# A change to a kernel

A Trainium2 kernel in raw Bass for eight cores. Each change is traced through the code before it is run; then its result is given, and at the end why.

## The inputs

From the reference program:

~~~python
D_MODEL = 1024
BATCH = 1
SEQ = 512
DEPTH = 1
MEM_LEN = 256
MEM_HEADS = 4
MEM_HEAD_DIM = D_MODEL // 8
RET_HEADS = 4
RET_QK_DIM = D_MODEL // 8
RET_V_DIM = D_MODEL // 4
RET_CHUNK = 128
ROPE_BASE = 10000.0
POOL_WINDOWS = (2, 4, 8, 16)
POOL_GROUP = D_MODEL // 8
POOL_WIDTH = POOL_GROUP * len(POOL_WINDOWS)
FFN_HIDDEN = 4 * D_MODEL
N_BRANCHES = 3
EPS = 1e-6
RET_QK_W = RET_HEADS * RET_QK_DIM
RET_V_W = RET_HEADS * RET_V_DIM
MEM_Q_W = MEM_HEADS * MEM_HEAD_DIM
COL_SIZES = (RET_QK_W, RET_QK_W, RET_V_W, RET_V_W, POOL_WIDTH, MEM_Q_W, N_BRANCHES * D_MODEL)
COL_SPLITS = tuple(int(s) for s in np.cumsum(COL_SIZES)[:-1])
IN_PROJ_W = int(sum(COL_SIZES))
kernel_name = "hybrid_retention_pool_memory_encoder"
_drawn_inputs = setup_inputs
def setup_inputs(seed: int = 0) -> dict:
    key = jax.random.key(seed)
    ks = jax.random.split(key, 20)
    f32 = jnp.float32
    def dense(k, shape, fan_in):
        return jax.random.normal(k, shape, f32) * (fan_in ** -0.5)
    base = 1.0 - 2.0 ** (-5.0 - jnp.arange(RET_HEADS, dtype=f32))
    base_logit = jnp.log(base) - jnp.log1p(-base)
    decay_logit = base_logit[None, None, :] + 0.05 * jax.random.normal(ks[3], (DEPTH, 2, RET_HEADS), f32)
    return {
        "x": jax.random.normal(ks[0], (BATCH, SEQ, D_MODEL), f32),
        "mem": jax.random.normal(ks[1], (BATCH, MEM_LEN, D_MODEL), f32),
        "w_in": dense(ks[2], (DEPTH, D_MODEL, IN_PROJ_W), D_MODEL),
        "ret_decay_logit": decay_logit,
        "w_ret_o": dense(ks[4], (DEPTH, RET_V_W, D_MODEL), RET_V_W),
        "w_pool_grp": dense(ks[5], (DEPTH, len(POOL_WINDOWS), POOL_GROUP, POOL_GROUP), POOL_GROUP),
        "pool_scale": 1.0 + 0.1 * jax.random.normal(ks[6], (DEPTH, POOL_WIDTH), f32),
        "w_pool_o": dense(ks[7], (DEPTH, POOL_WIDTH, D_MODEL), POOL_WIDTH),
        "w_mem_kv": dense(ks[8], (DEPTH, D_MODEL, 2 * MEM_Q_W), D_MODEL),
        "w_mem_o": dense(ks[9], (DEPTH, MEM_Q_W, D_MODEL), MEM_Q_W),
        "w_out": dense(ks[10], (DEPTH, D_MODEL, D_MODEL), D_MODEL),
        "w_ff1": dense(ks[11], (DEPTH, D_MODEL, FFN_HIDDEN), D_MODEL),
        "w_ff2": dense(ks[12], (DEPTH, FFN_HIDDEN, D_MODEL), FFN_HIDDEN),
        "norm1_g": 1.0 + 0.05 * jax.random.normal(ks[13], (DEPTH, D_MODEL), f32),
        "norm2_g": 1.0 + 0.05 * jax.random.normal(ks[14], (DEPTH, D_MODEL), f32),
        "mem_norm_g": 1.0 + 0.05 * jax.random.normal(ks[15], (D_MODEL,), f32),
        "final_norm_g": 1.0 + 0.05 * jax.random.normal(ks[16], (D_MODEL,), f32),
    }
def setup_inputs(seed=0):
    import zlib
    import numpy as np
    out = dict(_drawn_inputs(seed))
    spreads = {}
    factors = {'mem_norm_g': 8.0, 'pool_scale': 4.135, 'norm2_g': 3.112}
    for name, (base, spread) in spreads.items():
        noise = np.random.default_rng([zlib.crc32(name.encode()), seed]).standard_normal(out[name].shape)
        drawn = base * np.exp(spread * noise) if base else spread * noise
        out[name] = __import__('jax').numpy.asarray(drawn.astype(out[name].dtype))
    for name, factor in factors.items():
        out[name] = (out[name] * factor).astype(out[name].dtype)
    return out
~~~

## The kernel

This version passes the check below. Parts that the changes do not touch are left out, as marked.

~~~python
from contextlib import ExitStack
import numpy as np
import concourse.bass as bass
from concourse import mybir
FP32 = mybir.dt.float32
FP32R = mybir.dt.float32r
ALU = mybir.AluOpType
ACT = mybir.ActivationFunctionType
AX = mybir.AxisListType
CORES = 8
P = 128
D = 1024
S = 512
TOK = S // CORES
KD = D // P
TT = S // P
M = 256
MT = M // P
HEADS = 4
VD = 256
HALF = D // 2
POOL_WINDOWS = (2, 4, 8, 16)
HALO = max(POOL_WINDOWS) // 2
NEAR = TOK + 2 * HALO
OWN = slice(HALO, HALO + TOK)
HIDDEN = 4 * D
FF_GROUPS = HIDDEN // D
EPS = 1e-6
QK_SCALE = float(P) ** -0.5
BLOCK = 2048
RING = 10
CHUNKS = 3
KB = 1024
SBUF_BASE, SBUF_END = 16512, 229344
STAGES, BLOCKS = {}, 0
# ... lines 36 to 38 left out
    STAGES[_name] = (BLOCKS, _count)
    BLOCKS += _count
BANK_USES = ([f"xt{t}{c}" for t in range(TT) for c in range(2)] + [f"k{i}" for i in range(HEADS)]
             + ["qm", "gate_r", "qmT"] + [f"mt{t}{c}" for t in range(MT) for c in range(2)] + ["gate_p"]
             + [f"mk{i}" for i in range(HEADS)] + ["sT0", "sT1", "pool", "ms", "gate_m", "g"]
             + [f"G{q}" for q in range(4)] + ["eT", "mix", "vx", "vy", "yT"] + [f"am{q}" for q in range(4)]
             + ["o_pool", "retT", "ax", "ay", "o_ret", "attT", "o_mem0", "o_mem1", "mrgT0", "out0", "mrgT1", "out1", "x1T0",
# ... lines 46 to 48 left out
BANK_OF = {name: (n % 8, n // 8) for n, name in enumerate(BANK_USES)}
KEY_STAGES = ("k", "mk")
BY_BLOCKS = {"vx": "v", "vy": "v", "ax": "mv", "ay": "mv", "o_mem1": "o_mem", "out1": "out"}
KEY_BLOCKS = [n for stage in KEY_STAGES for n in range(STAGES[stage][0], sum(STAGES[stage]))]
def used_count(n):
    return n + 1 - sum(b <= n for b in KEY_BLOCKS)
def encoder_kernel(nc, x_rot, x_half, mem, stream, params, ident_d, cos_d, sin_d, dist_d, band_d, pair_d,
                   grp_d, gain_rows_d, sel_d, out):
    ctx = ExitStack()
    with ctx:
        top = [SBUF_BASE]
        def at(name, offset, width, dtype=FP32, parts=P):
            assert offset + 4 * width <= SBUF_END, name
            return nc.alloc_sbuf_tensor_at(name, [parts, width], dtype, offset=offset)
        def sb(name, width, dtype=FP32, parts=P):
            offset = -(-top[0] // 32) * 32
            top[0] = offset + 4 * width
            return at(name, offset, width, dtype, parts)
        def region(kb):
            here = [top[0]]
            top[0] += kb * KB
            end = top[0]
            def placed(name, width, dtype=FP32, parts=P):
                offset, here[0] = here[0], here[0] + 4 * width
                assert here[0] <= end, name
                return at(name, offset, width, dtype, parts)
            def again():
                here[0] = end - kb * KB
            return placed, again
        def sem(name):
            return ctx.enter_context(nc.semaphore(name))
        def tiles(t, width):
            return t[:, :].rearrange("p (k s) -> p k s", s=width)
        def r32(ap):
            return ap.bitcast(FP32)
        ring = [sb(f"ring{s}", BLOCK) for s in range(RING)]
        placed, again = region(16)
        x_nat = tiles(placed("x_nat", TT * D), D)
# ... lines 87 to 89 left out
        mem_hi, mem_lo = tiles(mr_hi, D), tiles(mr_lo, D)
# ... lines 91 to 93 left out
        row_hi, row_lo = tiles(hr_hi, D), tiles(hr_lo, D)
# ... lines 95 to 101 left out
        mem_nat = tiles(placed("mem_nat", MT * D), D)
# ... lines 103 to 107 left out
        GT = tiles(placed("GT", KD * 256), 256)
# ... lines 109 to 117 left out
        qm_nat = placed("qm_nat", S)
        q_swap, q_cos, q_sin = (placed(n, HEADS * TOK) for n in ("q_swap", "q_cos", "q_sin"))
        again()
        pool_nat, expo, scores = placed("pool_nat", S), placed("expo", S), placed("scores", 2 * S)
        mixT, swish, o_nat, att_nat = placed("mixT", 256), placed("swish", S), placed("o_nat", S), placed("att_nat", 256)
# ... lines 123 to 125 left out
        junk = placed("square_junk", D)
        again()
        decay = placed("decay", TT * HEADS * TOK)
# ... lines 129 to 132 left out
        ident, pair = sb("ident", P), sb("pair", P)
        par = sb("params", 3 * KD + 4 + 2 * HEADS)
        g1, g_mem, g2 = (par[:, KD * j:KD * (j + 1)] for j in range(3))
        pscale, logit = par[:, 3 * KD:3 * KD + 4], par[:, 3 * KD + 4:]
        tiny = sb
        ssq, msq, rms = tiny("ssq", 8), tiny("msq", 8), tiny("rms", 8)
        minus_half = tiny("minus_half", 8)
        lg_work, exp_abs, lg_z, lg_z2, log_g = (tiny(n, 8) for n in ("lg_work", "exp_abs", "lg_z", "lg_z2", "log_g"))
        row_max, row_sum, row_inv = tiny("row_max", 2), tiny("row_sum", 2), tiny("row_inv", 2)
        stats, moments = tiny("stats", 12), tiny("moments", 4)
# ... lines 143 to 145 left out
        bank = [ctx.enter_context(nc.psum_tensor(f"bank{b}", [P, S], FP32)) for b in range(8)]
        raw_in = [sem(f"raw_in{s}") for s in range(RING)]
        rows_in = [sem(f"rows_in{s}") for s in range(TT + MT)]
        params_in, ident_in, rope_in, dist_in = sem("params_in"), sem("ident_in"), sem("rope_in"), sem("dist_in")
# ... lines 150 to 154 left out
        scores_set, scores_rounded, rope_set = sem("scores_set"), sem("scores_rounded"), sem("rope_set")
        bank_full = [sem(f"bank_full{b}") for b in range(8)]
        bank_free = [sem(f"bank_free{b}") for b in range(8)]
        consts_set = sem("consts_set")
        squares_summed, msq_set, rms_set, normed = (sem(n) for n in ("squares_summed", "msq_set", "rms_set", "normed"))
        hT_ready, near_ready, memT_ready = sem("hT_ready"), sem("near_ready"), sem("memT_ready")
        logit_abs, logit_exp, log_decay_set, decay_set = (sem(n) for n in ("logit_abs", "logit_exp", "log_decay_set",
                                                                           "decay_set"))
        halves_swapped, sin_done, kT_ready = sem("halves_swapped"), sem("sin_done"), sem("kT_ready")
        qm_copied, q_swapped, q_sin_done, qT_ready = (sem(n) for n in ("qm_copied", "q_swapped", "q_sin_done",
                                                                       "qT_ready"))
# ... lines 166 to 168 left out
        pool_copied, mixT_ready, yT_ready = sem("pool_copied"), sem("mixT_ready"), sem("yT_ready")
        sig_set = sem("sig_set")
# ... lines 171 to 178 left out
        def psum(name):
            return bank[BANK_OF[name][0]]
        def free_sem(name):
            return bank_free[BANK_OF[name][0]]
        def full(name):
            stage = BY_BLOCKS.get(name, name)
            if stage in STAGES:
                first, count = STAGES[stage]
                return block_used, used_count(first + count - 1)
            if name[0] == "k":
                return keys_done, int(name[1]) + 1
            if name[:2] == "mk":
                return mem_keys_done, int(name[2]) + 1
            b = BANK_OF[name][0]
            counted = [u for u in BANK_USES if BANK_OF[u][0] == b and u not in STAGES and u not in BY_BLOCKS
                       and u[0] != "k" and u[:2] != "mk"]
            return bank_full[b], counted.index(name) + 1
        def by_gain(gain, k0, k1, width):
            return gain[:, k0:k1].unsqueeze(2).broadcast_to([P, k1 - k0, width])
        block = ctx.enter_context(nc.Block())
        @block.sync
        def _(sp):
            def load_blocks(stage):
                first, count = STAGES[stage]
                for n in range(first, first + count):
                    if n >= RING:
                        old = n - RING
                        if old in KEY_BLOCKS:
                            sp.wait_ge(chunks_split, 4 * (KEY_BLOCKS.index(old) + 1))
                        else:
                            sp.wait_ge(block_used, used_count(old))
                    whole = D if n == BLOCKS - 1 else BLOCK
                    sp.dma_start(ring[n % RING][:, 0:whole], stream[n][:, 0:whole]).then_inc(raw_in[n % RING], 16)
                    if whole < BLOCK:
                        sp.dma_start(ring[n % RING][:, whole:], stream[n][:, whole:]).then_inc(tail_in, 16)
            sp.dma_start(x_nat[:, 0, :], x_rot[0:P, :]).then_inc(rows_in[0], 16)
            sp.dma_start(ident[:, :], ident_d).then_inc(ident_in, 16)
            sp.dma_start(par[:, :], params).then_inc(params_in, 16)
            for t in range(1, TT):
                sp.dma_start(x_nat[:, t, :], x_rot[t * P:(t + 1) * P, :]).then_inc(rows_in[t], 16)
            load_blocks("k")
            sp.dma_start(dist[:, :], dist_d).then_inc(dist_in, 16)
            sp.dma_start(cos[0:P // 2, :], cos_d).then_inc(rope_in, 16)
            sp.dma_start(sin[P // 2:P, :], sin_d).then_inc(rope_in, 16)
            load_blocks("qm")
            for t in range(MT):
                sp.dma_start(mem_nat[:, t, :], mem[t * P:(t + 1) * P, :]).then_inc(rows_in[TT + t], 16)
            for dst, src in ((band[0:NEAR, :], band_d), (grp[:, :], grp_d), (pair[:, :], pair_d)):
                sp.dma_start(dst, src).then_inc(late_in, 16)
            for stage in list(STAGES)[2:]:
                if stage == "out":
                    sp.wait_ge(GT_ready, 4)
                    for dst, src in ((xh[:, :], x_half), (gain_rows[:, :], gain_rows_d), (sel[:, :], sel_d)):
                        sp.dma_start(dst, src).then_inc(final_in, 16)
                load_blocks(stage)
            for c in range(2):
                cols = slice(c * HALF // 2, (c + 1) * HALF // 2)
                sp.wait_ge(y_ready[c], 1)
                sp.dma_start(out[:, cols], y[:, cols]).then_inc(stored, 16)
            sp.wait_ge(stored, 32)
        LATE, FINAL = 3 * 16, 3 * 16
        def chunk_free(q):
            if q % KD == KD - 1:
                return keys_done, HEADS
            return chunk_used, q + 1 - q // KD
        @block.tensor
        def _(pe):
            def open_bank(name):
                b, uses = BANK_OF[name]
                if uses:
                    pe.wait_ge(bank_free[b], uses)
            def block_in(n):
                pe.wait_ge(raw_in[n % RING], 16 * (n // RING + 1))
                return ring[n % RING]
            def project(stage, lhs, blocks=None):
                first, count = STAGES[stage]
                dst = psum(stage)
                for b in range(count) if blocks is None else blocks:
                    if b == 0:
                        open_bank(stage)
                    w = block_in(first + b)
                    for kk in range(2):
                        k = 2 * b + kk
                        if first + b == BLOCKS - 1 and kk:
                            pe.wait_ge(tail_in, 16)
                        for half in range(2):
                            c = kk * D + half * HALF
                            last = pe.matmul(dst[half * TOK:(half + 1) * TOK, :], lhs(k), w[:, c:c + HALF],
                                             start=k == 0, stop=k == 2 * count - 1)
                    last.then_inc(block_used, 1)
# ... lines 269 to 285 left out
            def transpose_halves(name, src, first, tiles):
                open_bank(name)
                for c in range(tiles):
                    cols = slice((first + c) * P, (first + c + 1) * P)
                    last = pe.transpose(psum(name)[:, c * P:(c + 1) * P], src[:, cols], ident[:, :])
                last.then_inc(full(name)[0], 1)
            def halves_of(tile):
                return lambda j: tile[:, j * TOK:(j + 1) * TOK]
            def own(k):
                return hN[:, k, OWN]
            def three(dst, wh, wl, xh, xl, first, last):
                pe.matmul(dst, wh, xh, start=first, stop=False)
                pe.matmul(dst, wh, xl, start=False, stop=False)
                return pe.matmul(dst, wl, xh, start=False, stop=last)
            def keys(stage, x_hi, x_lo, width, done):
                for i in range(HEADS):
                    open_bank(f"{stage}{i}")
                for k in range(KD):
                    q = KEY_STAGES.index(stage) * KD + k
                    pe.wait_ge(chunks_split, q + 1)
                    for i in range(HEADS):
                        c = (q % CHUNKS) * S + i * P
                        last = three(psum(f"{stage}{i}")[:, 0:width], wk_hi[:, c:c + P], wk_lo[:, c:c + P],
                                     x_hi[:, k, :], x_lo[:, k, :], k == 0, k == KD - 1)
                        if k == KD - 1:
                            last.then_inc(done, 1)
                    if k < KD - 1:
                        last.then_inc(chunk_used, 1)
# ... lines 314 to 325 left out
                            last = pe.matmul(psum(uses[i])[half * TOK:(half + 1) * TOK, 0:width], lhs(k, head),
                                             w[:, c:c + width], start=k == 0, stop=k == KD - 1)
                    last.then_inc(block_used, 1)
            def turn_rows(kind, t, rows, s):
                pe.wait_ge(normed, s + 1)
                for c in range(2):
                    name = f"{kind}{t}{c}"
                    open_bank(name)
                    for j in range(4):
                        f = (4 * c + j) * P
                        last = pe.transpose(psum(name)[:, j * P:(j + 1) * P], rows[:, t, f:f + P], ident[:, :])
                    last.then_inc(full(name)[0], 1)
            pe.wait_ge(ident_in, 16)
            for t in range(TT):
                turn_rows("xt", t, x_nat, t)
            pe.wait_ge(hT_ready, 2 * TT)
            keys("k", hT_hi, hT_lo, S, keys_done)
            pe.wait_ge(near_ready, 1)
            project("qm", own)
            project("gate_r", own)
            pe.wait_ge(qm_copied, 1)
            transpose_halves("qmT", qm_nat, 0, 4)
            for t in range(MT):
                turn_rows("mt", t, mem_nat, TT + t)
            project("gate_p", own)
            pe.wait_ge(memT_ready, 2 * MT)
            keys("mk", memT_hi, memT_lo, M, mem_keys_done)
            pe.wait_ge(kT_ready, HEADS)
# ... lines 354 to 432 left out
            def am_head(k, head):
                c = (head % 2) * P + (head // 2) * TOK
                return amT[:, k, c:c + TOK]
# ... lines 436 to 442 left out
            def att_head(head):
                return attT[:, (head % 2) * P + (head // 2) * TOK:(head % 2) * P + (head // 2 + 1) * TOK]
            for part in range(2):
                project_part("o_mem", att_head, part)
            def turn_merged(part):
                pe.wait_ge(merged, part + 1)
                transpose_halves(f"mrgT{part}", sig["r"], 2 * part, 2)
# ... lines 450 to 467 left out
            def turn_hidden(g):
                pe.wait_ge(relu_set, g + 1)
                transpose_halves(f"hidT{g}", relu[g % 2], 0, 4)
# ... lines 471 to 483 left out
            def hidden(k):
                return halves_of(hidT[k // KD])(k % KD)
# ... lines 486 to 495 left out
            last.then_inc(full("norm_f")[0], 1)
        @block.scalar
        def _(act):
            def square_rows(s, rows):
                act.wait_ge(rows_in[s], 16)
                if s:
                    act.wait_ge(squares_summed, s)
                act.activation(junk[:, :], rows, ACT.Square, accum_out=ssq[:, s:s + 1]).then_inc(squares_summed, 1)
            def sigmoid(dst, name):
                act.wait_ge(*full(name))
                act.activation(dst[:, :], psum(name)[:, :], ACT.Sigmoid).then_inc(sig_set, 1)
            def round_turned(name, dst):
                act.wait_ge(*full(name))
                act.activation(dst, psum(name)[:, :].rearrange("p (k n) -> p k n", n=P), ACT.Copy)\
                    .then_inc(turned_rounded, 1)
            def round_x(t):
                for c in range(2):
                    round_turned(f"xt{t}{c}", hT_hi[:, 4 * c:4 * c + 4, t * P:(t + 1) * P])
            def round_chunk(q, gain):
                n, k = KEY_BLOCKS[q // 4], q % KD
                act.wait_ge(raw_in[n % RING], 16 * (n // RING + 1))
                if q >= CHUNKS:
                    act.wait_ge(*chunk_free(q - CHUNKS))
                act.activation(wk_hi[:, (q % CHUNKS) * S:(q % CHUNKS + 1) * S],
                               ring[n % RING][:, (q % 4) * S:(q % 4 + 1) * S], ACT.Copy, scale=gain[:, k:k + 1])\
                    .then_inc(chunk_rounded, 1)
            def round_rows(s, dst, src):
                act.wait_ge(normed, s + 1)
                act.activation(dst, src, ACT.Copy).then_inc(rows_rounded, 1)
            for t in range(TT):
                square_rows(t, x_nat[:, t, :])
                if t >= 2:
                    round_x(t - 2)
            round_x(2)
            act.wait_ge(params_in, 16)
            round_chunk(0, g1)
            round_x(3)
            for q in range(1, CHUNKS):
                round_chunk(q, g1)
            act.wait_ge(logit_abs, 1)
            act.activation(exp_abs[:, :], lg_work[:, :], ACT.Exp).then_inc(logit_exp, 1)
            for q in range(CHUNKS, 6):
                round_chunk(q, g1)
            half = P // 2
            act.wait_ge(rope_in, 32)
            act.activation(cos[half:P, :], cos[0:half, :], ACT.Copy).then_inc(rope_set, 1)
            act.activation(sin[0:half, :], sin[half:P, :], ACT.Copy, scale=-1.0).then_inc(rope_set, 1)
            for q in range(6, KD):
                round_chunk(q, g1)
            act.wait_ge(log_decay_set, 1)
            act.activation(decay[:, :], decay[:, :], ACT.Exp).then_inc(decay_set, 1)
            for i in range(HEADS):
                act.wait_ge(*full(f"k{i}"))
# ... lines 549 to 551 left out
                act.activation(dst[0:half, :], src[half:P, :], ACT.Copy)
                act.activation(dst[half:P, :], src[0:half, :], ACT.Copy).then_inc(halves_swapped, 1)
            act.wait_ge(keys_done, HEADS)
            act.wait_ge(near_ready, 1)
            for t in range(TT):
                round_rows(t, row_hi[:, t, :], x_nat[:, t, :])
            act.wait_ge(*full("qm"))
            act.activation(qm_nat[:, :], psum("qm")[:, :], ACT.Copy).then_inc(qm_copied, 1)
            act.wait_ge(qm_copied, 1)
            act.sem_inc(free_sem("qm"), 1)
            sigmoid(sig["r"], "gate_r")
            act.wait_ge(*full("qmT"))
            turned = psum("qmT")[:, :].rearrange("p (h c n) -> p h c n", c=2, n=TOK)
            swap = q_swap[:, :].rearrange("p (h n) -> p h n", n=TOK)
# ... lines 566 to 578 left out
            for i in range(HEADS):
                act.wait_ge(*full(f"mk{i}"))
                act.activation(mkT[:, i, :], psum(f"mk{i}")[:, 0:M], ACT.Copy).then_inc(mkT_ready, 1)
            for t in range(MT):
                round_rows(TT + t, mem_hi[:, t, :], mem_nat[:, t, :])
            for jj in range(2):
                act.wait_ge(scores_set, jj + 1)
                act.activation(sT_hi[:, jj * S:(jj + 1) * S], scores[:, jj * S:(jj + 1) * S], ACT.Copy)\
                    .then_inc(scores_rounded, 1)
            act.wait_ge(*full("pool"))
            act.activation(pool_nat[0:NEAR, :], psum("pool")[0:NEAR, :], ACT.Copy).then_inc(pool_copied, 1)
            act.wait_ge(max_set, 1)
            for i in range(2):
                act.activation(expo[:, i * M:(i + 1) * M], psum("ms")[:, i * M:(i + 1) * M], ACT.Exp,
# ... lines 593 to 596 left out
            act.wait_ge(*full("eT"))
            act.activation(aT_hi, psum("eT")[:, :], ACT.Copy).then_inc(expo_rounded, 1)
            act.wait_ge(*full("mix"))
            act.activation(mixT[:, :], psum("mix")[:, 0:4 * TOK], ACT.Copy).then_inc(mixT_ready, 1)
            act.wait_ge(*full("retT"))
            act.activation(retT[:, :], psum("retT")[:, :], ACT.Copy).then_inc(retT_ready, 1)
# ... lines 603 to 610 left out
            def square_hidden(g):
                act.wait_ge(*full(f"hidT{g}"))
                act.activation(hidT[g][:, :], psum(f"hidT{g}")[:, :], ACT.Square).then_inc(hidT_ready, 1)
# ... lines 614 to 626 left out
            act.wait_ge(x2_squared, 2)
            act.activation(y[:, HALF // 2:], x2g[:, HALF // 2:], ACT.Copy, scale=rms_f[:, 0:1]).then_inc(y_ready[1], 1)
        @block.vector
        def _(dve):
            steps = [0]
            def link(ins):
                ins.then_inc(vec_step, 1)
                steps[0] += 1
                dve.wait_ge(vec_step, steps[0])
            def mean_square(s):
                if s < TT:
                    dve.wait_ge(squares_summed, s + 1)
                dve.tensor_scalar(msq[:, s:s + 1], ssq[:, s:s + 1], 1.0 / D, EPS, ALU.mult, ALU.add)\
                    .then_inc(msq_set, 1)
            def norm_rows(s, rows):
                dve.wait_ge(rms_set, s + 1)
                dve.tensor_scalar(rows, rows, rms[:, s:s + 1], None, ALU.mult).then_inc(normed, 1)
            def gained(name, dst, gain, k0, k1, width):
                dve.wait_ge(*full(name))
                return dve.tensor_tensor(dst, psum(name)[:, 0:(k1 - k0) * width]
                                         .rearrange("p (k n) -> p k n", n=width),
                                         by_gain(gain, k0, k1, width), ALU.mult)
            def rest_of_turned(name, count, dst, hi):
                dve.wait_ge(turned_rounded, count)
                return dve.tensor_tensor(dst, psum(name)[:, :].rearrange("p (k n) -> p k n", n=P), r32(hi),
                                         ALU.subtract)
            def rest_of_x(t):
                for c in range(2):
                    name = f"xt{t}{c}"
                    tile = (slice(None), slice(4 * c, 4 * c + 4), slice(t * P, (t + 1) * P))
                    rest_of_turned(name, 2 * t + c + 1, hT_lo[tile], hT_hi[tile]).then_inc(free_sem(name), 1)
            def rest_of_chunk(q, gain):
                n, k, c = KEY_BLOCKS[q // 4], q % KD, slice((q % CHUNKS) * S, (q % CHUNKS + 1) * S)
                dve.wait_ge(chunk_rounded, q + 1)
                dve.scalar_tensor_tensor(out=wk_lo[:, c], in0=ring[n % RING][:, (q % 4) * S:(q % 4 + 1) * S],
                                         scalar=gain[:, k:k + 1], in1=r32(wk_hi[:, c]), op0=ALU.mult,
                                         op1=ALU.subtract).then_inc(chunks_split, 1)
            def rest_of_rows(s, dst, src, hi):
                dve.wait_ge(rows_rounded, s + 1)
                dve.tensor_tensor(dst, src, r32(hi), ALU.subtract).then_inc(rows_split, 1)
            dve.memset(ssq2[:, :], 0.0)
            dve.memset(ssq_f[:, :], 0.0)
            for t in range(TT):
                mean_square(t)
                norm_rows(t, x_nat[:, t, :])
                if t >= 2:
                    rest_of_x(t - 2)
            rest_of_x(2)
            dve.wait_ge(params_in, 16)
            rest_of_chunk(0, g1)
            rest_of_x(3)
            for t in range(TT):
                for c in range(2):
                    b, uses = BANK_OF[f"xt{t}{c}"]
                    dve.wait_ge(bank_free[b], uses + 1)
            dve.sem_inc(hT_ready, 2 * TT)
            for q in range(1, CHUNKS):
                rest_of_chunk(q, g1)
            link(dve.tensor_tensor(hN, r32(hT_hi[:, :, 0:NEAR]), r32(hT_lo[:, :, 0:NEAR]), ALU.add))
            dve.tensor_tensor(hN, hN, by_gain(g1, 0, KD, NEAR), ALU.mult).then_inc(near_ready, 1)
            dve.tensor_scalar(lg_work[:, :], logit, -1.0, None, ALU.mult).then_inc(vec_step, 1)
            steps[0] += 1
            dve.wait_ge(vec_step, steps[0])
# ... lines 690 to 704 left out
                rest_of_chunk(q, g1)
            dve.wait_ge(dist_in, 16)
            dve.wait_ge(squares_summed, TT)
            by_head = decay[:, :].rearrange("p (j h n) -> p j h n", h=HEADS, n=TOK)
            for i in range(HEADS):
                dve.tensor_scalar(far[:, :], dist[:, :], 0.0, log_g[:, i:i + 1], ALU.max, ALU.mult)
                link(dve.tensor_scalar(near[:, :], dist[:, :], 0.0, log_g[:, 4 + i:5 + i], ALU.min, ALU.mult))
# ... lines 712 to 716 left out
            for t in range(MT):
                s = TT + t
                dve.wait_ge(rows_in[s], 16)
                if t:
                    dve.wait_ge(msq_set, s)
                link(dve.scalar_tensor_tensor(out=mem_squares, in0=mem_nat[:, t, :], scalar=1.0, in1=mem_nat[:, t, :],
                                              op0=ALU.mult, op1=ALU.mult, accum_out=ssq[:, s:s + 1]))
                mean_square(s)
                norm_rows(s, mem_nat[:, t, :])
            dve.wait_ge(rope_set, 2)
            for i in range(HEADS):
# ... lines 728 to 732 left out
                dve.wait_ge(free_sem(name), BANK_OF[name][1] + 1)
                dve.wait_ge(sin_done, i + 1)
                dve.tensor_tensor(kT[:, i, :], k_cos[:, :], k_sin[i % 2][:, :], ALU.add).then_inc(kT_ready, 1)
            for t in range(TT):
                rest_of_rows(t, row_lo[:, t, :], x_nat[:, t, :], row_hi[:, t, :])
            dve.wait_ge(sig_set, 1)
            dve.sem_inc(free_sem("gate_r"), 1)
            dve.wait_ge(q_swapped, 1)
            turned = psum("qmT")[:, :].rearrange("p (h c n) -> p h c n", c=2, n=TOK)
            q_cos_h = q_cos[:, :].rearrange("p (h n) -> p h n", n=TOK)
            dve.tensor_tensor(q_cos_h, turned[:, :, 0, :], cos[:, OWN].unsqueeze(1).broadcast_to([P, HEADS, TOK]),
                              ALU.mult).then_inc(free_sem("qmT"), 1)
            dve.wait_ge(free_sem("qmT"), BANK_OF["qmT"][1] + 1)
            dve.wait_ge(q_sin_done, 1)
            dve.tensor_tensor(qT[:, :], q_cos[:, :], q_sin[:, :], ALU.add).then_inc(qT_ready, 1)
# ... lines 748 to 759 left out
            for t in range(MT):
                rest_of_rows(TT + t, mem_lo[:, t, :], mem_nat[:, t, :], mem_hi[:, t, :])
            dve.wait_ge(decay_set, 1)
            for jj in range(2):
                name = f"sT{jj}"
                dve.wait_ge(*full(name))
                dve.scalar_tensor_tensor(out=scores[:, jj * S:(jj + 1) * S], in0=psum(name)[:, :], scalar=QK_SCALE,
                                         in1=decay[:, jj * S:(jj + 1) * S], op0=ALU.mult, op1=ALU.mult)\
                    .then_inc(scores_set, 1)
            for jj in range(2):
                c = slice(jj * S, (jj + 1) * S)
                dve.wait_ge(scores_rounded, jj + 1)
                dve.tensor_tensor(sT_lo[:, c], scores[:, c], r32(sT_hi[:, c]), ALU.subtract).then_inc(sT_ready, 1)
            dve.wait_ge(sig_set, 2)
            dve.sem_inc(free_sem("gate_p"), 1)
            dve.wait_ge(mkT_ready, HEADS)
# ... lines 776 to 787 left out
            dve.reciprocal(row_inv[:, :], row_sum[:, :])
            def pair_of_tiles(name, dst, q, gain, ready):
                gained(name, dst[:, 2 * q:2 * q + 2, :], gain, 2 * q, 2 * q + 2, 256).then_inc(ready, 1)
                dve.wait_ge(ready, q + 1)
                dve.sem_inc(free_sem(name), 1)
            dve.wait_ge(sig_set, 3)
            dve.sem_inc(free_sem("gate_m"), 1)
            dve.wait_ge(sig_set, 4)
            dve.tensor_tensor(swish[:, :], swish[:, :], psum("g")[:, :], ALU.mult).then_inc(free_sem("g"), 1)
            dve.wait_ge(free_sem("g"), BANK_OF["g"][1] + 1)
            for q in range(4):
                pair_of_tiles(f"G{q}", GT, q, g1, GT_ready)
# ... lines 800 to 868 left out
            def relu_group(g):
                name = f"ff1_{g}"
                dve.wait_ge(*full(name))
                if g >= 2:
                    dve.wait_ge(*full(f"hidT{g - 2}"))
                dve.tensor_scalar(relu[g % 2][:, :], psum(name)[:, :], 0.0, None, ALU.max).then_inc(relu_set, 1)
                dve.wait_ge(relu_set, g + 1)
                dve.sem_inc(free_sem(name), 1)
# ... lines 877 to 903 left out
        def _(pool):
            pool.memset(minus_half[:, :], -0.5).then_inc(consts_set, 1)
            pool.wait_ge(consts_set, 1)
            def inv_sqrt(dst, src, width):
                return pool.tensor_tensor(dst, src, minus_half[:, 0:width], ALU.pow)
            for t in range(TT):
                pool.wait_ge(msq_set, t + 1)
                inv_sqrt(rms[:, t:t + 1], msq[:, t:t + 1], 1).then_inc(rms_set, 1)
            for s in range(TT, TT + MT):
                pool.wait_ge(msq_set, s + 1)
                inv_sqrt(rms[:, s:s + 1], msq[:, s:s + 1], 1).then_inc(rms_set, 1)
            pool.wait_ge(rope_set, 2)
            for i in range(HEADS):
                pool.wait_ge(halves_swapped, i + 1)
                if i >= 2:
                    pool.wait_ge(kT_ready, i - 1)
                pool.tensor_tensor(k_sin[i % 2][:, :], swapped[i % 2][:, :], sin[:, :], ALU.mult).then_inc(sin_done, 1)
            pool.wait_ge(q_swapped, 1)
            pool.tensor_tensor(q_sin[:, :].rearrange("p (h n) -> p h n", n=TOK),
                               q_swap[:, :].rearrange("p (h n) -> p h n", n=TOK),
                               sin[:, OWN].unsqueeze(1).broadcast_to([P, HEADS, TOK]), ALU.mult)\
                .then_inc(q_sin_done, 1)
            pool.wait_ge(var_set, 1)
            inv_sqrt(ret_rstd[:, :], ret_var[:, :], 2).then_inc(rstd_set, 1)
            pool.wait_ge(ms_f_set, 1)
            inv_sqrt(rms_f[:, :], ms_f[:, :], 2).then_inc(rms_f_set, 1)
def rotated_rows(core):
    return (np.arange(S) + core * TOK - HALO) % S
# ... lines 932 to 934 left out
    own = core * TOK + np.arange(TOK)
# ... lines 936 to 956 left out
def blocks_of(w):
    k, cols = w.shape[0] // P, w.shape[1]
    per = BLOCK // cols
    return w.reshape(k // per, per, P, cols).transpose(0, 2, 1, 3).reshape(k // per, P, BLOCK)
def by_halves(w):
    return w.reshape(-1, 2, KD // 2, P, w.shape[1]).transpose(0, 2, 1, 3, 4).reshape(w.shape)
def weight_stream(w_in, w_ret_o, w_pool_o, w_mem_kv, w_mem_o, w_out, w_ff1, w_ff2):
    w = w_in[0]
    q, k, v, g = w[:, 0:512], w[:, 512:1024], w[:, 1024:2048], w[:, 2048:3072]
    pool, mq, gates = w[:, 3072:3584], w[:, 3584:4096], w[:, 4096:]
    parts = {"k": k, "qm": np.concatenate([q, mq], axis=1), "gate_r": gates[:, 0:D], "gate_p": gates[:, D:2 * D],
             "gate_m": gates[:, 2 * D:], "mk": w_mem_kv[0][:, 0:512], "mv": w_mem_kv[0][:, 512:], "pool": pool,
             "g": g, "v": v, "o_pool": w_pool_o[0], "o_mem": w_mem_o[0], "o_ret": by_halves(w_ret_o[0]),
             "out": by_halves(w_out[0]), "ff2": by_halves(w_ff2[0])}
    for j in range(FF_GROUPS):
        parts[f"ff1_{j}"] = by_halves(w_ff1[0][:, j * D:(j + 1) * D])
    return np.ascontiguousarray(np.concatenate([blocks_of(parts[s]) for s in STAGES]))
def kernel(x, mem, w_in, ret_decay_logit, w_ret_o, w_pool_grp, pool_scale, w_pool_o, w_mem_kv, w_mem_o, w_out,
           w_ff1, w_ff2, norm1_g, norm2_g, mem_norm_g, final_norm_g):
    from concourse.bass_utils import run_bass_kernel_spmd
    def by_tile(gain):
        return gain.reshape(-1, P).T
    g2 = norm2_g[0].reshape(2, KD // 2, P).transpose(2, 1, 0).reshape(P, KD)
    params = np.ascontiguousarray(np.concatenate(
        [by_tile(norm1_g[0]), by_tile(mem_norm_g), g2, by_tile(pool_scale[0]),
         np.broadcast_to(ret_decay_logit[0].reshape(1, 2 * HEADS), (P, 2 * HEADS))], axis=1))
# ... lines 983 to 991 left out
        own = x[0, core * TOK:(core + 1) * TOK]
# ... lines 993 to 997 left out
    ap = {name: nc.dram_tensor(f"in_{name}", a.shape, FP32, kind="ExternalInput").ap()
          for name, a in in_maps[0].items()}
    out = nc.dram_tensor("out", (P, HALF), FP32, kind="ExternalOutput").ap()
# ... lines 1001 to 1005 left out
    rows = [result.results[c]["out"].reshape(2, TOK, HALF).transpose(1, 0, 2).reshape(TOK, D) for c in range(CORES)]
    return np.concatenate(rows)[None]
~~~

## The check

Each version is built for the chip and then run in the instruction-level simulator with its race detector on. The run must end, and the outputs must be finite and agree with the reference within bounds. A version can fail by a data race, a semaphore race, a deadlock, NaN or inf, wrong values, a read of memory that it has not written, or a refusal by the build. The simulator fills memory that was never written with NaN and refuses most reads of bytes that still belong to an earlier tile.

## Change 1, to the kernel above

~~~diff
--- before.py
+++ after.py
@@ -39,7 +39,7 @@
     STAGES[_name] = (BLOCKS, _count)
     BLOCKS += _count
 BANK_USES = ([f"xt{t}{c}" for t in range(TT) for c in range(2)] + [f"k{i}" for i in range(HEADS)]
-             + ["qm", "gate_r", "qmT"] + [f"mt{t}{c}" for t in range(MT) for c in range(2)] + ["gate_p"]
+             + ["own", "qm", "gate_r", "qmT"] + [f"mt{t}{c}" for t in range(MT) for c in range(2)] + ["gate_p"]
              + [f"mk{i}" for i in range(HEADS)] + ["sT0", "sT1", "pool", "ms", "gate_m", "g"]
              + [f"G{q}" for q in range(4)] + ["eT", "mix", "vx", "vy", "yT"] + [f"am{q}" for q in range(4)]
              + ["o_pool", "retT", "ax", "ay", "o_ret", "attT", "o_mem0", "o_mem1", "mrgT0", "out0", "mrgT1", "out1", "x1T0",
@@ -136,7 +136,8 @@
         pscale, logit = par[:, 3 * KD:3 * KD + 4], par[:, 3 * KD + 4:]
         tiny = sb
         ssq, msq, rms = tiny("ssq", 8), tiny("msq", 8), tiny("rms", 8)
-        minus_half = tiny("minus_half", 8)
+        score_div, score_scale, own_rms = tiny("score_div", TT), tiny("score_scale", TT), tiny("own_rms", 2)
+        minus_half, warm = tiny("minus_half", 8), tiny("warm", 8)
         lg_work, exp_abs, lg_z, lg_z2, log_g = (tiny(n, 8) for n in ("lg_work", "exp_abs", "lg_z", "lg_z2", "log_g"))
         row_max, row_sum, row_inv = tiny("row_max", 2), tiny("row_sum", 2), tiny("row_inv", 2)
         stats, moments = tiny("stats", 12), tiny("moments", 4)
@@ -157,6 +158,7 @@
         bank_free = [sem(f"bank_free{b}") for b in range(8)]
         consts_set = sem("consts_set")
         squares_summed, msq_set, rms_set, normed = (sem(n) for n in ("squares_summed", "msq_set", "rms_set", "normed"))
+        score_scale_set, own_set, rms_clear = sem("score_scale_set"), sem("own_set"), sem("rms_clear")
         hT_ready, near_ready, memT_ready = sem("hT_ready"), sem("near_ready"), sem("memT_ready")
         logit_abs, logit_exp, log_decay_set, decay_set = (sem(n) for n in ("logit_abs", "logit_exp", "log_decay_set",
                                                                            "decay_set"))
@@ -211,10 +213,7 @@
                     sp.dma_start(ring[n % RING][:, 0:whole], stream[n][:, 0:whole]).then_inc(raw_in[n % RING], 16)
                     if whole < BLOCK:
                         sp.dma_start(ring[n % RING][:, whole:], stream[n][:, whole:]).then_inc(tail_in, 16)
-            sp.dma_start(x_nat[:, 0, :], x_rot[0:P, :]).then_inc(rows_in[0], 16)
-            sp.dma_start(ident[:, :], ident_d).then_inc(ident_in, 16)
-            sp.dma_start(par[:, :], params).then_inc(params_in, 16)
-            for t in range(1, TT):
+            for t in range(TT):
                 sp.dma_start(x_nat[:, t, :], x_rot[t * P:(t + 1) * P, :]).then_inc(rows_in[t], 16)
             load_blocks("k")
             sp.dma_start(dist[:, :], dist_d).then_inc(dist_in, 16)
@@ -326,8 +325,8 @@
                             last = pe.matmul(psum(uses[i])[half * TOK:(half + 1) * TOK, 0:width], lhs(k, head),
                                              w[:, c:c + width], start=k == 0, stop=k == KD - 1)
                     last.then_inc(block_used, 1)
-            def turn_rows(kind, t, rows, s):
-                pe.wait_ge(normed, s + 1)
+            def turn_rows(kind, t, rows, rows_sem, count):
+                pe.wait_ge(rows_sem, count)
                 for c in range(2):
                     name = f"{kind}{t}{c}"
                     open_bank(name)
@@ -337,16 +336,22 @@
                     last.then_inc(full(name)[0], 1)
             pe.wait_ge(ident_in, 16)
             for t in range(TT):
-                turn_rows("xt", t, x_nat, t)
+                turn_rows("xt", t, x_nat, rows_in[t], 16)
             pe.wait_ge(hT_ready, 2 * TT)
             keys("k", hT_hi, hT_lo, S, keys_done)
+            pe.wait_ge(rms_set, 1)
+            open_bank("own")
+            for half in range(2):
+                last = pe.matmul(psum("own")[half * TOK:(half + 1) * TOK, 0:2], ident[:, OWN], rms[:, 0:2],
+                                 start=True, stop=True)
+            last.then_inc(full("own")[0], 1)
             pe.wait_ge(near_ready, 1)
             project("qm", own)
             project("gate_r", own)
             pe.wait_ge(qm_copied, 1)
             transpose_halves("qmT", qm_nat, 0, 4)
             for t in range(MT):
-                turn_rows("mt", t, mem_nat, TT + t)
+                turn_rows("mt", t, mem_nat, normed, t + 1)
             project("gate_p", own)
             pe.wait_ge(memT_ready, 2 * MT)
             keys("mk", memT_hi, memT_lo, M, mem_keys_done)
@@ -496,6 +501,10 @@
             last.then_inc(full("norm_f")[0], 1)
         @block.scalar
         def _(act):
+            act.dma_start(ident[:, :], ident_d).then_inc(ident_in, 16)
+            act.dma_start(par[:, :], params).then_inc(params_in, 16)
+            act.wait_ge(consts_set, 1)
+            act.activation(warm[:, :], minus_half[:, :], ACT.Square)
             def square_rows(s, rows):
                 act.wait_ge(rows_in[s], 16)
                 if s:
@@ -503,7 +512,7 @@
                 act.activation(junk[:, :], rows, ACT.Square, accum_out=ssq[:, s:s + 1]).then_inc(squares_summed, 1)
             def sigmoid(dst, name):
                 act.wait_ge(*full(name))
-                act.activation(dst[:, :], psum(name)[:, :], ACT.Sigmoid).then_inc(sig_set, 1)
+                act.activation(dst[:, :], psum(name)[:, :], ACT.Sigmoid, scale=own_rms[:, 0:1]).then_inc(sig_set, 1)
             def round_turned(name, dst):
                 act.wait_ge(*full(name))
                 act.activation(dst, psum(name)[:, :].rearrange("p (k n) -> p k n", n=P), ACT.Copy)\
@@ -519,23 +528,19 @@
                 act.activation(wk_hi[:, (q % CHUNKS) * S:(q % CHUNKS + 1) * S],
                                ring[n % RING][:, (q % 4) * S:(q % 4 + 1) * S], ACT.Copy, scale=gain[:, k:k + 1])\
                     .then_inc(chunk_rounded, 1)
-            def round_rows(s, dst, src):
-                act.wait_ge(normed, s + 1)
+            def round_rows(dst, src):
                 act.activation(dst, src, ACT.Copy).then_inc(rows_rounded, 1)
             for t in range(TT):
-                square_rows(t, x_nat[:, t, :])
-                if t >= 2:
-                    round_x(t - 2)
-            round_x(2)
+                round_x(t)
             act.wait_ge(params_in, 16)
-            round_chunk(0, g1)
-            round_x(3)
-            for q in range(1, CHUNKS):
+            for q in range(CHUNKS):
                 round_chunk(q, g1)
+            square_rows(0, x_nat[:, 0, :])
             act.wait_ge(logit_abs, 1)
             act.activation(exp_abs[:, :], lg_work[:, :], ACT.Exp).then_inc(logit_exp, 1)
             for q in range(CHUNKS, 6):
                 round_chunk(q, g1)
+                square_rows(q - CHUNKS + 1, x_nat[:, q - CHUNKS + 1, :])
             half = P // 2
             act.wait_ge(rope_in, 32)
             act.activation(cos[half:P, :], cos[0:half, :], ACT.Copy).then_inc(rope_set, 1)
@@ -554,9 +559,10 @@
             act.wait_ge(keys_done, HEADS)
             act.wait_ge(near_ready, 1)
             for t in range(TT):
-                round_rows(t, row_hi[:, t, :], x_nat[:, t, :])
+                round_rows(row_hi[:, t, :], x_nat[:, t, :])
             act.wait_ge(*full("qm"))
-            act.activation(qm_nat[:, :], psum("qm")[:, :], ACT.Copy).then_inc(qm_copied, 1)
+            act.wait_ge(own_set, 1)
+            act.activation(qm_nat[:, :], psum("qm")[:, :], ACT.Copy, scale=own_rms[:, 0:1]).then_inc(qm_copied, 1)
             act.wait_ge(qm_copied, 1)
             act.sem_inc(free_sem("qm"), 1)
             sigmoid(sig["r"], "gate_r")
@@ -580,13 +586,15 @@
                 act.wait_ge(*full(f"mk{i}"))
                 act.activation(mkT[:, i, :], psum(f"mk{i}")[:, 0:M], ACT.Copy).then_inc(mkT_ready, 1)
             for t in range(MT):
-                round_rows(TT + t, mem_hi[:, t, :], mem_nat[:, t, :])
+                act.wait_ge(normed, t + 1)
+                round_rows(mem_hi[:, t, :], mem_nat[:, t, :])
             for jj in range(2):
-                act.wait_ge(scores_set, jj + 1)
+                act.wait_ge(scores_set, 2 * (jj + 1))
                 act.activation(sT_hi[:, jj * S:(jj + 1) * S], scores[:, jj * S:(jj + 1) * S], ACT.Copy)\
                     .then_inc(scores_rounded, 1)
             act.wait_ge(*full("pool"))
-            act.activation(pool_nat[0:NEAR, :], psum("pool")[0:NEAR, :], ACT.Copy).then_inc(pool_copied, 1)
+            act.activation(pool_nat[0:NEAR, :], psum("pool")[0:NEAR, :], ACT.Copy, scale=rms[0:NEAR, 0:1])\
+                .then_inc(pool_copied, 1)
             act.wait_ge(max_set, 1)
             for i in range(2):
                 act.activation(expo[:, i * M:(i + 1) * M], psum("ms")[:, i * M:(i + 1) * M], ACT.Exp,
@@ -634,12 +642,10 @@
                 steps[0] += 1
                 dve.wait_ge(vec_step, steps[0])
             def mean_square(s):
-                if s < TT:
-                    dve.wait_ge(squares_summed, s + 1)
                 dve.tensor_scalar(msq[:, s:s + 1], ssq[:, s:s + 1], 1.0 / D, EPS, ALU.mult, ALU.add)\
                     .then_inc(msq_set, 1)
             def norm_rows(s, rows):
-                dve.wait_ge(rms_set, s + 1)
+                dve.wait_ge(rms_set, s - TT + 2)
                 dve.tensor_scalar(rows, rows, rms[:, s:s + 1], None, ALU.mult).then_inc(normed, 1)
             def gained(name, dst, gain, k0, k1, width):
                 dve.wait_ge(*full(name))
@@ -666,22 +672,19 @@
                 dve.tensor_tensor(dst, src, r32(hi), ALU.subtract).then_inc(rows_split, 1)
             dve.memset(ssq2[:, :], 0.0)
             dve.memset(ssq_f[:, :], 0.0)
+            dve.memset(rms[:, :], 0.0).then_inc(rms_clear, 1)
             for t in range(TT):
-                mean_square(t)
-                norm_rows(t, x_nat[:, t, :])
-                if t >= 2:
-                    rest_of_x(t - 2)
-            rest_of_x(2)
-            dve.wait_ge(params_in, 16)
-            rest_of_chunk(0, g1)
-            rest_of_x(3)
+                rest_of_x(t)
             for t in range(TT):
                 for c in range(2):
                     b, uses = BANK_OF[f"xt{t}{c}"]
                     dve.wait_ge(bank_free[b], uses + 1)
             dve.sem_inc(hT_ready, 2 * TT)
-            for q in range(1, CHUNKS):
+            dve.wait_ge(params_in, 16)
+            for q in range(CHUNKS):
                 rest_of_chunk(q, g1)
+            dve.wait_ge(squares_summed, 1)
+            mean_square(0)
             link(dve.tensor_tensor(hN, r32(hT_hi[:, :, 0:NEAR]), r32(hT_lo[:, :, 0:NEAR]), ALU.add))
             dve.tensor_tensor(hN, hN, by_gain(g1, 0, KD, NEAR), ALU.mult).then_inc(near_ready, 1)
             dve.tensor_scalar(lg_work[:, :], logit, -1.0, None, ALU.mult).then_inc(vec_step, 1)
@@ -705,6 +708,9 @@
                 rest_of_chunk(q, g1)
             dve.wait_ge(dist_in, 16)
             dve.wait_ge(squares_summed, TT)
+            link(dve.tensor_scalar(score_div[:, :], ssq[:, 0:TT], 1.0 / (D * QK_SCALE), EPS / QK_SCALE,
+                                   ALU.mult, ALU.add))
+            dve.reciprocal(score_scale[:, :], score_div[:, :]).then_inc(score_scale_set, 1)
             by_head = decay[:, :].rearrange("p (j h n) -> p j h n", h=HEADS, n=TOK)
             for i in range(HEADS):
                 dve.tensor_scalar(far[:, :], dist[:, :], 0.0, log_g[:, i:i + 1], ALU.max, ALU.mult)
@@ -718,7 +724,7 @@
                 s = TT + t
                 dve.wait_ge(rows_in[s], 16)
                 if t:
-                    dve.wait_ge(msq_set, s)
+                    dve.wait_ge(msq_set, t + 1)
                 link(dve.scalar_tensor_tensor(out=mem_squares, in0=mem_nat[:, t, :], scalar=1.0, in1=mem_nat[:, t, :],
                                               op0=ALU.mult, op1=ALU.mult, accum_out=ssq[:, s:s + 1]))
                 mean_square(s)
@@ -733,6 +739,10 @@
                 dve.wait_ge(free_sem(name), BANK_OF[name][1] + 1)
                 dve.wait_ge(sin_done, i + 1)
                 dve.tensor_tensor(kT[:, i, :], k_cos[:, :], k_sin[i % 2][:, :], ALU.add).then_inc(kT_ready, 1)
+            dve.wait_ge(*full("own"))
+            dve.tensor_scalar(own_rms[:, :], psum("own")[:, 0:2], 1.0, None, ALU.mult).then_inc(own_set, 1)
+            dve.wait_ge(own_set, 1)
+            dve.sem_inc(free_sem("own"), 1)
             for t in range(TT):
                 rest_of_rows(t, row_lo[:, t, :], x_nat[:, t, :], row_hi[:, t, :])
             dve.wait_ge(sig_set, 1)
@@ -760,12 +770,15 @@
             for t in range(MT):
                 rest_of_rows(TT + t, mem_lo[:, t, :], mem_nat[:, t, :], mem_hi[:, t, :])
             dve.wait_ge(decay_set, 1)
+            dve.wait_ge(score_scale_set, 1)
             for jj in range(2):
                 name = f"sT{jj}"
                 dve.wait_ge(*full(name))
-                dve.scalar_tensor_tensor(out=scores[:, jj * S:(jj + 1) * S], in0=psum(name)[:, :], scalar=QK_SCALE,
-                                         in1=decay[:, jj * S:(jj + 1) * S], op0=ALU.mult, op1=ALU.mult)\
-                    .then_inc(scores_set, 1)
+                for j in (2 * jj, 2 * jj + 1):
+                    here, there = slice((j % 2) * 256, (j % 2 + 1) * 256), slice(j * 256, (j + 1) * 256)
+                    dve.scalar_tensor_tensor(out=scores[:, there], in0=psum(name)[:, here],
+                                             scalar=score_scale[:, j:j + 1], in1=decay[:, there],
+                                             op0=ALU.mult, op1=ALU.mult).then_inc(scores_set, 1)
             for jj in range(2):
                 c = slice(jj * S, (jj + 1) * S)
                 dve.wait_ge(scores_rounded, jj + 1)
@@ -793,7 +806,8 @@
             dve.wait_ge(sig_set, 3)
             dve.sem_inc(free_sem("gate_m"), 1)
             dve.wait_ge(sig_set, 4)
-            dve.tensor_tensor(swish[:, :], swish[:, :], psum("g")[:, :], ALU.mult).then_inc(free_sem("g"), 1)
+            dve.scalar_tensor_tensor(out=swish[:, :], in0=psum("g")[:, :], scalar=own_rms[:, 0:1], in1=swish[:, :],
+                                     op0=ALU.mult, op1=ALU.mult).then_inc(free_sem("g"), 1)
             dve.wait_ge(free_sem("g"), BANK_OF["g"][1] + 1)
             for q in range(4):
                 pair_of_tiles(f"G{q}", GT, q, g1, GT_ready)
@@ -906,11 +920,9 @@
             pool.wait_ge(consts_set, 1)
             def inv_sqrt(dst, src, width):
                 return pool.tensor_tensor(dst, src, minus_half[:, 0:width], ALU.pow)
-            for t in range(TT):
-                pool.wait_ge(msq_set, t + 1)
-                inv_sqrt(rms[:, t:t + 1], msq[:, t:t + 1], 1).then_inc(rms_set, 1)
-            for s in range(TT, TT + MT):
-                pool.wait_ge(msq_set, s + 1)
+            pool.wait_ge(rms_clear, 1)
+            for n, s in enumerate((0, TT, TT + 1)):
+                pool.wait_ge(msq_set, n + 1)
                 inv_sqrt(rms[:, s:s + 1], msq[:, s:s + 1], 1).then_inc(rms_set, 1)
             pool.wait_ge(rope_set, 2)
             for i in range(HEADS):
~~~

### Trace

1. Hunks in order.
 - `BANK_USES` gains `"own"` at index 12, so every later name moves one bank on.
 - New SBUF tiles: `score_div`, `score_scale`, `own_rms`, `warm`.
 - New semaphores: `score_scale_set`, `own_set`, `rms_clear`.
 - SP loses the `ident` and `par` loads; ACT issues them.
 - `turn_rows` takes a semaphore and a count: `rows_in[t]` for x, `normed` at `t + 1` for mem.
 - PE adds two matmuls of `ident[:, OWN]` against `rms[:, 0:2]` into `own`.
 - ACT adds a warm-up Square, scales the sigmoids, `qm` and `pool`, moves the squares after the first chunks, and drops the `normed` wait from `round_rows`.
 - DVE no longer normalises x, clears `rms`, copies `own_rms`, builds `score_scale`, and writes scores in four pieces.
 - Pool computes only `rms` columns 0, 4 and 5.

2. Bank order. Is any open now waiting on something PE does later? A name at index n waits for index n-8, and that pairing is unchanged where both names follow `own`.
 - The new pairs are own(12)-xt20, qm(13)-xt21, gate_r-xt30, qmT-xt31, mt00..mt11(16..19)-k0..k3 and gate_p(20)-own.
 - The xt banks are freed by `rest_of_x`.
 - k0..k3 are freed in the DVE loop that produces `kT_ready`. Its inputs are `keys_done`, ACT's `halves_swapped` and Pool's `sin_done`, none of which needs an mt transpose.
 - own is freed by `dve.sem_inc(free_sem("own"), 1)`, after that loop and after `own_set`. Bank 4 then stands at 2, and gate_p waits for 2.
 There is no cycle here.

3. `full("own")`. The name is not a stage, nor does it begin with `k` or `mk`. In bank 4 the counted names begin xt20, own, so the wait is `bank_full[4] >= 2`. PE increments it once for xt20 and once on the last `own` matmul. The counts agree.

4. The own matmul. `ident[:, OWN]` is columns 8..71, K=128 and M=64, and the outputs are partitions 0..63 and 64..127. Each output row n receives `rms[8+n, 0:2]`.
 - Who writes column 1? Pool computes only 0, 4 and 5, but `dve.memset(rms[:, :], 0.0).then_inc(rms_clear, 1)` writes it. Pool waits for `rms_clear` before column 0, and PE waits for `rms_set` 1, so both columns are written before the read.
 - Both matmuls have `start=True` in one bank. The PSUM page of the Trainium skill says a clear covers only the quadrants written, and these are disjoint.
 - Pool's later writes go to columns 4 and 5, which are other bytes.

5. Are those the right tokens? `rotated_rows` begins at `core * TOK - HALO`, so tile 0 rows 8..71 are the core's own tokens. Gates, g and qm are projected with both halves holding tokens on partitions, so `own_rms[:, 0:1]` fits both. `pool` covers rows 0..79 and takes `rms[0:NEAR, 0:1]`, whose order for ACT is inherited through `own_set`.

6. Algebra for keys and values. Keys and the `row_hi`/`row_lo` rows are now raw, so each score needs rms squared for its key token.
 - `score_div` = ssq/(D·QK_SCALE) + EPS/QK_SCALE, and its reciprocal is QK_SCALE/(mean square + EPS). That is the needed factor.
 - The query factor arrives through the scaled `qm_nat` copy.
 - Rope, the matmuls and the g1 gains are linear.
 - For jj=0, j=0,1 use PSUM 0:256 and 256:512 and scores 0:256 and 256:512. For jj=1, j=2,3 use the same PSUM halves and scores 512:768 and 768:1024. This matches decay's `(j h n)` layout, 256 per tile.
 - For `swish`, (g·rms)·sigmoid(g·rms) is right. Its only PSUM tensor is in0.
 The values hold.

7. Counts on `scores_set`: four increments, with ACT waiting for 2 and 4. All come from DVE in its own order, and the later `scores_rounded` waits are unchanged. The lines that free the sT banks are left out.

8. The norm counts. `mean_square(0)` takes `msq_set` to 1, and mem t=0 and t=1 take it to 2 and 3. Pool waits for 1, 2 and 3 and raises `rms_set` to 1, 2 and 3. `norm_rows` for s=4 and 5 waits for s-TT+2 = 2 and 3. `normed` reaches 1 and 2, which PE and ACT await. For t=1, DVE waits for `msq_set` 2, the finished first mem mean. `rows_rounded` still counts 4 x rows and then 2 mem rows. All match.

9. Does the moved square create a cycle? DVE finishes chunks 0..2 and then waits for `squares_summed` 1. ACT reaches `square_rows(0)` after rounding chunks 0..2, which need no freed chunk since `q >= CHUNKS` is false, and before its wait on `logit_abs`. DVE then proceeds to `near_ready` and the logit. Squares 1, 2 and 3 ride on q=3, 4 and 5. Chunk 3 waits for `chunk_used` 1, which PE gives once `hT_ready` and the first chunk are there. DVE's wait for `TT` follows its chunk 5. ACT reaches the third extra square without needing it.

10. ACT's wait on `own_set` before the `qm` copy: DVE reaches `own_set` after the k loop, which needs only ACT work before that point. PE issues `own` after `keys` and before `qm`, and `mean_square(0)` comes long before. The wait is satisfiable.

11. Does anything else use the `junk` bytes now that the squares run later? Decay, placed after an `again()`, is written only after `dve.wait_ge(squares_summed, TT)`. `qm_nat` is written later by ACT, after DVE has passed that wait and set `own_set`. `hN` is written after only `squares_summed` 1, and its placement line is left out. It must stay live beside decay until the gates, so an overlap with junk is unlikely but not proved by the printed lines.

12. Late raw reads. `x_nat` is no longer written in place, so PE's transposes, ACT's squares and the row rounding are all reads after `rows_in`. ACT waits for each `rows_in` inside `square_rows` before `round_rows`, and `near_ready` and `keys_done` still guard the destination bytes.

13. Loads and small operands.
 - The DMA page of the Trainium skill lists ACT among the issuers of plain copies. `ident_in` is awaited by PE. `params_in` is awaited by ACT and by DVE before chunk 0.
 - Warm-up: `minus_half` is ordered by `consts_set`, and `warm` is never read.
 - `score_div` is linked before the reciprocal. `score_scale_set` and `own_set` are awaited before use, which matters because the VectorE page warns that a same-engine read after write is not safe without a semaphore.
 - Scale operands are [P,1] fp32 in SBUF, which ScalarE accepts.
 - SBUF grows by about 128 bytes. The total cannot be formed from the printed lines.

14. Weighing. No fault was met. The riskiest new access is the read of `rms[:, 0:2]`, and `pool.wait_ge(rms_clear, 1)` with PE's `rms_set` wait closes it. What remains is the unseen placement of `junk`, the SBUF total and unseen waits. The forecast is a pass.

Verdict before the run: it passes the check (chance of passing: 83 in 100).

### Result

The version passed the check. It also gave the right result on a Trainium2 chip.

## Why change 1 passed

A near version failed with a semaphore race:

~~~text
SemaphoreRace: DVE (I-1518) increments semaphore 152:consts_set from 1 to 2 and is not ordered after Pool (I-1899)'s wait for it >= 1, which can be met by Pool (I-1898) (incremented it to 1) and also by this update: on hardware the wait may pass after either.
~~~

From that version to this one:

~~~diff
--- before.py
+++ after.py
@@ -138,5 +138,5 @@
         ssq, msq, rms = tiny("ssq", 8), tiny("msq", 8), tiny("rms", 8)
         score_div, score_scale, own_rms = tiny("score_div", TT), tiny("score_scale", TT), tiny("own_rms", 2)
-        minus_half = tiny("minus_half", 8)
+        minus_half, warm = tiny("minus_half", 8), tiny("warm", 8)
         lg_work, exp_abs, lg_z, lg_z2, log_g = (tiny(n, 8) for n in ("lg_work", "exp_abs", "lg_z", "lg_z2", "log_g"))
         row_max, row_sum, row_inv = tiny("row_max", 2), tiny("row_sum", 2), tiny("row_inv", 2)
@@ -159,5 +159,5 @@
         consts_set = sem("consts_set")
         squares_summed, msq_set, rms_set, normed = (sem(n) for n in ("squares_summed", "msq_set", "rms_set", "normed"))
-        score_scale_set, own_set = sem("score_scale_set"), sem("own_set")
+        score_scale_set, own_set, rms_clear = sem("score_scale_set"), sem("own_set"), sem("rms_clear")
         hT_ready, near_ready, memT_ready = sem("hT_ready"), sem("near_ready"), sem("memT_ready")
         logit_abs, logit_exp, log_decay_set, decay_set = (sem(n) for n in ("logit_abs", "logit_exp", "log_decay_set",
@@ -505,5 +505,5 @@
             act.dma_start(par[:, :], params).then_inc(params_in, 16)
             act.wait_ge(consts_set, 1)
-            act.activation(junk[:, 0:8], minus_half[:, :], ACT.Square)
+            act.activation(warm[:, :], minus_half[:, :], ACT.Square)
             def square_rows(s, rows):
                 act.wait_ge(rows_in[s], 16)
@@ -673,5 +673,5 @@
             dve.memset(ssq2[:, :], 0.0)
             dve.memset(ssq_f[:, :], 0.0)
-            dve.memset(rms[:, :], 0.0).then_inc(consts_set, 1)
+            dve.memset(rms[:, :], 0.0).then_inc(rms_clear, 1)
             for t in range(TT):
                 rest_of_x(t)
@@ -921,5 +921,5 @@
             def inv_sqrt(dst, src, width):
                 return pool.tensor_tensor(dst, src, minus_half[:, 0:width], ALU.pow)
-            pool.wait_ge(consts_set, 2)
+            pool.wait_ge(rms_clear, 1)
             for n, s in enumerate((0, TT, TT + 1)):
                 pool.wait_ge(msq_set, n + 1)
~~~

The change adds a second cross-engine fact that Pool must know before it touches `rms`: DVE has cleared it. PE reads `rms[:, 0:2]`, but Pool computes only columns 0, 4 and 5, so column 1 comes from the memset alone, and the clear must precede Pool's write of column 0. The passing version gives that fact its own semaphore: `dve.memset(rms[:, :], 0.0).then_inc(rms_clear, 1)`, met by `pool.wait_ge(rms_clear, 1)`. PE's `rms_set` wait then covers both columns.

The near version put the clear on `consts_set`, which Pool's own `minus_half` memset also raises. Pool's `pool.wait_ge(consts_set, 1)` before the powers was meant to prove that memset done. With two unordered producers, DVE's increment could meet it. The message says this: DVE I-1518 is not ordered after Pool I-1899's wait for >= 1, which Pool I-1898 or that update can satisfy. ACT's `act.wait_ge(consts_set, 1)` before the warm-up read of `minus_half` had the same exposure, though the message names only Pool's wait. The rule comes from the message: a wait that either of two unordered increments can meet is a race. In the passing version `consts_set` has one printed producer again.

The near diff also moved the warm-up output from `junk` to `warm`; the message does not concern that.

The trace in hindsight. Step 4 decided it: it found who writes column 1 and quoted the `rms_clear` increment and named Pool's wait for it (step 14 quotes that wait), which order the clear before Pool's power. Step 13 closed ACT's wait with "`minus_half` is ordered by `consts_set`", which is true, but did not say that a sole producer is what makes it so.

The recounted numbers hold: bank 4 stands at 2 for gate_p, `msq_set` and `rms_set` reach 3, `scores_set` 4, and the new tiles add 128 bytes if each is padded to 32.

Step 11 left `hN` against `junk` to unprinted placement lines and called overlap "unlikely"; step 7 left the freeing of the sT banks. The pass, on simulator and chip, settles both doubts and the space total.

To carry over. When a change makes a second engine announce something, check that the semaphore has no existing wait at a lower count which the new increment could also meet; a separate semaphore per unordered producer closes it.
